# A change to a kernel

A Trainium2 kernel in raw Bass. Each change is traced through the code before it is run; then its result is given, and at the end why.

## The inputs

From the reference program:

~~~python
D_MODEL = 1024
BATCH = 1
SEQ = 2048
DEPTH = 1
N_MIXERS = 2
N_LRU = (DEPTH + N_MIXERS - 1) // N_MIXERS
N_SSD = DEPTH // N_MIXERS
CONV_W = 4
EPS = 1e-6
LRU_WIDTH = D_MODEL
LRU_HEADS = 8
LRU_BLOCK = LRU_WIDTH // LRU_HEADS
LRU_C = 8.0
SSD_D_INNER = 2 * D_MODEL
SSD_HEAD_DIM = 64
SSD_HEADS = SSD_D_INNER // SSD_HEAD_DIM
SSD_GROUPS = 4
SSD_HPG = SSD_HEADS // SSD_GROUPS
SSD_STATE = 128
SSD_CHUNK = 128
SSD_CONV_DIM = SSD_D_INNER + 2 * SSD_GROUPS * SSD_STATE
SSD_IN_DIM = SSD_D_INNER + SSD_CONV_DIM + SSD_HEADS
N_EXPERTS = 16
N_EXPERT_GROUPS = 4
EXPERTS_PER_GROUP = N_EXPERTS // N_EXPERT_GROUPS
TOP_K = 2
D_EXPERT = D_MODEL // 4
kernel_name = "hybrid_rglru_ssd_grouped_moe_adaln"
~~~

The reference program's inputs, by name, type and shape:

~~~text
x: float32 [1, 2048, 1024]
c: float32 [1, 1024]
ada_w: float32 [1, 1024, 6144]
ada_b: float32 [1, 6144]
norm1_g: float32 [1, 1024]
norm2_g: float32 [1, 1024]
lru_w_in: float32 [1, 1024, 2048]
lru_conv_w: float32 [1, 4, 1024]
lru_conv_b: float32 [1, 1024]
lru_wa: float32 [1, 8, 128, 128]
lru_ba: float32 [1, 1024]
lru_wx: float32 [1, 8, 128, 128]
lru_bx: float32 [1, 1024]
lru_lambda: float32 [1, 1024]
lru_w_out: float32 [1, 1024, 1024]
ssd_w_in: float32 [0, 1024, 5152]
ssd_conv_w: float32 [0, 4, 3072]
ssd_conv_b: float32 [0, 3072]
ssd_dt_bias: float32 [0, 32]
ssd_a_log: float32 [0, 32]
ssd_d: float32 [0, 32]
ssd_norm_g: float32 [0, 2048]
ssd_w_out: float32 [0, 2048, 1024]
router_w: float32 [1024, 16]
router_b: float32 [16]
moe_w_gate: float32 [1, 16, 1024, 256]
moe_w_up: float32 [1, 16, 1024, 256]
moe_w_down: float32 [1, 16, 256, 1024]
final_norm_g: float32 [1024]
~~~

## The kernel

This version passes the check below. Parts that the changes do not touch are left out, as marked.

~~~python
import concourse.bass as bass
from concourse import mybir
from contextlib import ExitStack
F32 = mybir.dt.float32
F32R = mybir.dt.float32r
I32 = mybir.dt.int32
ALU = mybir.AluOpType
ACT = mybir.ActivationFunctionType
AX = mybir.AxisListType
ds = bass.ds
P = 128
D = 1024
S = 2048
KD = D // P
NT = S // P
NB = 512
EPS = 1e-6
LRU_C = 8.0
CONV = 4
HALF = S // 2
E = 16
# ... lines 22 to 24 left out
TOPK = 2
MAXB = S * TOPK // P + E
LEAD = 3
WE = KD * 2 * FE + FE // P * D
def at_least(it, k):
    return not isinstance(it, int) or it >= k
# ... lines 31 to 44 left out
def norm_and_transpose(nc, sem, cst, io, hT_hi, hT_lo, cond, pre):
    ctx = ExitStack()
    with ctx:
        sb = lambda n, s, d=F32: ctx.enter_context(nc.sbuf_tensor(n, s, d))
        ps = lambda n, s: ctx.enter_context(nc.psum_tensor(n, s, F32))
        KQ, AB, XB = 2, 4, 4
# ... lines 51 to 56 left out
        xt = sb("n_x", [P, XB, D])
        hn = sb("n_hn", [P, XB, D])
        ssq, std, rstd = sb("n_ssq", [P, XB]), sb("n_std", [P, XB]), sb("n_rstd", [P, XB])
# ... lines 60 to 64 left out
        x_in = [sem(f"x_in{u}") for u in range(XB)]
# ... lines 66 to 75 left out
        def _(sp):
# ... lines 77 to 87 left out
            def load(it, u):
                if not at_least(it, 1):
                    return
                if at_least(it, XB):
                    sp.wait_ge(scaled, it - (XB - 1))
                sp.dma_start(xt[:, u], io["x"][0, ds(it * P, P), :]).then_inc(x_in[u], 16)
            pipelined(sp, NT, XB, [(load, 0)], XB)
            col = lambda a: a.rearrange("(j p) -> p j", p=P)
            with nc.allow_non_contiguous_dma(reason="small vectors by channel"):
                for dst, src in ((pre["lam"][:], "lru_lambda"), (pre["cb"][:], "lru_conv_b"),
                                 (pre["gb"][:, 0], "lru_ba"), (pre["gb"][:, 1], "lru_bx")):
                    sp.dma_start(dst, col(io[src][0]), allow_slow_non_contiguous=True).then_inc(vec_in, 16)
                for w in range(CONV):
                    sp.dma_start(pre["cw"][:, :, w], col(io["lru_conv_w"][0, w]), allow_slow_non_contiguous=True)\
# ... lines 102 to 105 left out
        def _(act):
            act.wait_ge(c_in, 16)
            nc.scalar.activation(cth[:], ct[:], ACT.Tanh, scale=0.5).then_inc(cth_ready, 1)
            def squares(it, u):
                act.wait_ge(x_in[u], it * 4 + 16 - u * 4)
                if at_least(it, XB):
                    act.wait_ge(rstd_ready, it - (XB - 1))
                nc.scalar.activation(junk[:], xt[:, u], ACT.Square, accum_out=ssq[:, u:u + 1]).then_inc(ssq_ready, 1)
                act.wait_ge(ssq_ready, it + 1)
                nc.scalar.activation(std[:, u:u + 1], ssq[:, u:u + 1], ACT.Sqrt, scale=1.0 / D,
                                     bias=cst["eps"][:]).then_inc(std_ready, 1)
            def high(it, u):
                act.wait_ge(turned, it + 1)
                act.nop(nofuse=True)
                nc.scalar.activation(hT_hi[:, :, ds(it * P, P)], pt[u % 2][:].rearrange("p (k n) -> p k n", k=KD),
                                     ACT.Copy).then_inc(hi_ready, 1)
            pipelined(act, NT, XB, [(squares, 0), (high, 3)], XB)
        @block.vector
        def _(dve):
# ... lines 125 to 159 left out
            def scale(it, u):
                dve.wait_ge(std_ready, it + 1)
                if at_least(it, XB):
                    dve.wait_ge(turned, it - (XB - 1))
# ... lines 164 to 167 left out
            def low(it, u):
                dve.wait_ge(hi_ready, it + 1)
                nc.vector.tensor_tensor(hT_lo[:, :, ds(it * P, P)], pt[u % 2][:].rearrange("p (k n) -> p k n", k=KD),
                                        hT_hi[:, :, ds(it * P, P)].bitcast(F32), ALU.subtract).then_inc(lo_ready, 1)
            pipelined(dve, NT, XB, [(scale, 0), (low, 3)], XB)
        @block.gpsimd
        def _(pool):
# ... lines 175 to 178 left out
            pipelined(pool, NT, XB, [(shift, 0)], XB)
        @block.tensor
        def _(pe):
            for n in range(NCH):
# ... lines 183 to 185 left out
                nc.tensor.matmul(pm[n % 2][:], cst["ones"][:], acc[:, n % 2, :], start=True, stop=True).then_inc(summed, 1)
            def turn(it, u):
# ... lines 188 to 190 left out
                for k in range(KD):
                    last = nc.tensor.transpose(pt[u % 2][:, k * P:(k + 1) * P], hn[:, u, k * P:(k + 1) * P], cst["ident"][:])
                last.then_inc(turned, 1)
            pipelined(pe, NT, XB, [(turn, 0)], XB)
def lru(nc, sem, cst, io, hT_hi, hT_lo, cond, pre, y_dram, mod_dram):
    ctx = ExitStack()
    with ctx:
        sb = lambda n, s, d=F32: ctx.enter_context(nc.sbuf_tensor(n, s, d))
        ps = lambda n, s: ctx.enter_context(nc.psum_tensor(n, s, F32))
        raw = {"x": pre["raw_x"], "g": sb("raw_g", [P, KD, P])}
        whi = {"x": sb("wx_hi", [P, KD, P], F32R), "g": sb("wg_hi", [P, KD, P], F32R)}
        wlo = {"x": sb("wx_lo", [P, KD, P], F32R), "g": sb("wg_lo", [P, KD, P], F32R)}
        gw = sb("gate_w", [P, 2, P])
        gwh, gwl = sb("gate_w_hi", [P, 2, P], F32R), sb("gate_w_lo", [P, 2, P], F32R)
        cw, cb, gb, dec = [pre[n] for n in ("cw", "cb", "gb", "dec")]
        sp_t = sb("sp_t", [P, 6, KD])
        xu = sb("xu", [P, 2, CONV - 1 + NB])
        zero = sb("zero3", [P, CONV - 1])
        XB, TR, TI, A, T, M, GE = [sb(n, [P, HALF]) for n in ("XB", "TR", "TI", "A", "T", "M", "GE")]
        XBh, XBl = sb("XBh", [P, NB], F32R), sb("XBl", [P, NB], F32R)
        carry = sb("carry", [P, 1])
        stg = sb("stg", [P, 2, KD // 4, NB])
        mtmp = sb("mtmp", [P, NB])
        macc = sb("macc", [P, NB])
        px = [ps("px0", [P, NB]), ps("px1", [P, NB])]
        pg = [ps("pg0", [P, NB]), ps("pg1", [P, NB])]
        pr, pi = ps("pr", [P, NB]), ps("pi", [P, NB])
        pmod = ps("pmod", [P, NB])
        mrow = sb("mod_row", [1, NB])
        raw_in = {"x": pre["raw_x_in"], "g": sem("raw_g_in")}
        hi_done = {"x": sem("wx_hi_done"), "g": sem("wg_hi_done")}
        lo_done = {"x": sem("wx_lo_done"), "g": sem("wg_lo_done")}
        gw_in = sem("gw_in")
        vec_in, s_a, s_b = pre["vec_in"], sem("sp_a"), sem("sp_b")
        gw_hi_done, gw_lo_done, xbh_done, xbl_done = [sem(n) for n in ("gw_hi_done", "gw_lo_done", "xbh_done", "xbl_done")]
        x_mm, g_mm, gate_mm = sem("x_mm"), sem("g_mm"), sem("gate_mm")
        xu_ready, halo_ready, tap0, tap1, tap2, conv = [sem(n) for n in
                                                       ("xu_ready", "halo_ready", "tap0", "tap1", "tap2", "conv")]
        tr_ready, ti_ready, a_ready, sq_ready, m_ready = [sem(n) for n in
                                                          ("tr_ready", "ti_ready", "a_ready", "sq_ready", "m_ready")]
        root_ready, ix_ready, b_ready, scan_ready, carried, gelu, y_ready, y_out = [sem(n) for n in
                          ("root_ready", "ix_ready", "b_ready", "scan_ready", "carried", "gelu", "y_ready", "y_out")]
        stg_in = [sem("stg_in0"), sem("stg_in1")]
        mt, ma, mo = sem("mod_tmp"), sem("mod_acc"), sem("mod_out")
        msum, bias_in, mrow_ready = sem("mod_sum"), sem("mod_bias_in"), sem("mod_row_ready")
# ... lines 236 to 239 left out
        NH = HALF // NB
        TH = HALF // P
# ... lines 242 to 248 left out
        def _(sp):
            def load_gate(j):
                sp.nop(nofuse=True)
                sp.dma_start(raw["g"][:], w_v[:, :, ds(j * P, P)]).then_inc(raw_in["g"], 16)
            def load_gw(j):
                sp.nop(nofuse=True)
                sp.dma_start(gw[:, 0], io["lru_wa"][0, ds(j, 1)].rearrange("o i q -> (o i) q")).then_inc(gw_in, 16)
                sp.dma_start(gw[:, 1], io["lru_wx"][0, ds(j, 1)].rearrange("o i q -> (o i) q")).then_inc(gw_in, 16)
            def store_y(j, h):
                sp.wait_ge(y_ready, 2 * j + h + 1)
                sp.nop(nofuse=True)
                sp.dma_start(y_v[:, ds(j, 1), h * TH:(h + 1) * TH, :].rearrange("p o t n -> p (o t) n"),
                             M[:].rearrange("p (t n) -> p t n", n=P)).then_inc(y_out, 16)
            def body(j, last):
                if not last:
                    sp.wait_ge(lo_done["x"], j + 1)
                    sp.dma_start(raw["x"][:], w_v[:, :, ds(j * P + (D + P), P)]).then_inc(raw_in["x"], 16)
                    sp.wait_ge(lo_done["g"], j + 1)
                    load_gate(j + 1)
                    sp.wait_ge(gw_lo_done, j + 1)
# ... lines 269 to 275 left out
            def load_bias(m):
                sp.nop(nofuse=True)
                sp.dma_start(mrow[:], io["ada_b"][0:1, ds(m * NB + 2 * D, NB)]).then_inc(bias_in, 16)
            def store_mod(m):
                sp.wait_ge(mrow_ready, m + 1)
                sp.nop(nofuse=True)
# ... lines 282 to 284 left out
            load_gw(0)
            load_bias(0)
            channels(sp, body)
            store_y(KD - 1, 1)
            store_mod(KD - 1)
            sp.wait_ge(y_out, 16 * 2 * KD)
        @block.scalar
        def _(act):
            act.wait_ge(raw_in["x"], 16)
            nc.scalar.activation(whi["x"][:], raw["x"][:], ACT.Copy).then_inc(hi_done["x"], 1)
            act.wait_ge(vec_in, 16 * (4 + CONV))
            nc.scalar.activation(sp_t[:, 0], pre["lam"][:], ACT.Abs).then_inc(s_a, 1)
            act.wait_ge(s_a, 1)
            nc.scalar.activation(sp_t[:, 1], sp_t[:, 0], ACT.Exp, scale=-1.0).then_inc(s_a, 1)
            act.wait_ge(s_b, 1)
# ... lines 300 to 373 stand in the diff
            nc.vector.memset(zero[:], 0.0).then_inc(zeroed, 1)
            dve.wait_ge(hi_done["x"], 1)
            nc.vector.tensor_tensor(wlo["x"][:], raw["x"][:], whi["x"][:].bitcast(F32), ALU.subtract).then_inc(lo_done["x"], 1)
            dve.wait_ge(s_a, 2)
            nc.vector.tensor_scalar(sp_t[:, 2], sp_t[:, 1], 1.0, None, ALU.add).then_inc(s_b, 1)
            dve.wait_ge(s_b, 1)
            nc.vector.tensor_scalar(sp_t[:, 4], sp_t[:, 2], -1.0, None, ALU.add).then_inc(s_b, 1)
            dve.wait_ge(s_b, 2)
            nc.vector.tensor_scalar(sp_t[:, 5], sp_t[:, 4], 0.0, None, ALU.is_equal).then_inc(s_b, 1)
            dve.wait_ge(s_b, 3)
            dve.wait_ge(s_a, 3)
            nc.vector.tensor_tensor(sp_t[:, 3], sp_t[:, 3], sp_t[:, 5], ALU.add).then_inc(s_b, 1)
            nc.vector.tensor_tensor(sp_t[:, 4], sp_t[:, 4], sp_t[:, 5], ALU.add).then_inc(s_b, 1)
            dve.wait_ge(s_b, 5)
            nc.vector.tensor_tensor(sp_t[:, 3], sp_t[:, 3], sp_t[:, 1], ALU.mult).then_inc(s_b, 1)
            nc.vector.reciprocal(sp_t[:, 5], sp_t[:, 4]).then_inc(s_b, 1)
            dve.wait_ge(s_b, 7)
            nc.vector.tensor_tensor(sp_t[:, 3], sp_t[:, 3], sp_t[:, 5], ALU.mult).then_inc(s_b, 1)
            nc.vector.tensor_scalar(sp_t[:, 0], pre["lam"][:], -1.0, 0.0, ALU.mult, ALU.max).then_inc(s_b, 1)
            dve.wait_ge(s_b, 9)
            nc.vector.tensor_tensor(sp_t[:, 3], sp_t[:, 3], sp_t[:, 0], ALU.add).then_inc(s_b, 1)
            dve.wait_ge(s_b, 10)
            nc.vector.tensor_scalar(pre["dec"][:, 0], sp_t[:, 3], LRU_C / 2, None, ALU.mult).then_inc(s_b, 1)
            nc.vector.tensor_scalar(pre["dec"][:, 1], sp_t[:, 3], -LRU_C / 2, None, ALU.mult).then_inc(s_b, 1)
            nc.vector.tensor_scalar(pre["gb"][:], pre["gb"][:], 0.5, None, ALU.mult).then_inc(s_b, 1)
            def finish(hh):
                dve.wait_ge(carried, hh)
                dve.wait_ge(gelu, hh * NH)
                nc.vector.tensor_tensor(M[:], M[:], GE[:], ALU.mult).then_inc(y_ready, 1)
            def mod_row(m):
# ... lines 404 to 457 stand in the diff
            KH = KD // 4
            NM = 4 * D // NB
            def load(m, q):
                pool.dma_start(stg[:, q % 2], ada_v[:, q * KH:(q + 1) * KH, ds(m * NB + 2 * D, NB)])\
                    .then_inc(stg_in[q % 2], 16)
            load(0, 0)
            load(0, 1)
            def body(m, last):
                for k in range(KD):
                    q = k // KH
                    if k % KH == 0:
                        pool.wait_ge(stg_in[q % 2], m * 32 + 16 * (q // 2 + 1))
                    if k == 0:
                        if at_least(m, 1):
                            pool.wait_ge(msum, m)
                        pool.nop(nofuse=True)
                        nc.gpsimd.tensor_scalar(macc[:], stg[:, q % 2, k % KH], cond[:, k:k + 1], 0.0, ALU.mult, ALU.add).then_inc(ma, 1)
                        continue
                    pool.wait_ge(ma, m * KD + k)
                    pool.nop(nofuse=True)
                    nc.gpsimd.tensor_scalar(mtmp[:], stg[:, q % 2, k % KH], cond[:, k:k + 1], 0.0, ALU.mult, ALU.add).then_inc(mt, 1)
                    pool.wait_ge(mt, m * (KD - 1) + k)
                    nc.gpsimd.tensor_tensor(macc[:], macc[:], mtmp[:], ALU.add).then_inc(ma, 1)
                    if k % KH == KH - 1:
                        pool.wait_ge(ma, m * KD + k + 1)
                        if q < 2:
                            load(m, q + 2)
                        elif not last:
# ... lines 486 to 491 left out
        def _(pe):
            def project(br, dst, tok, ks=range(KD)):
                for k in ks:
                    cols = slice(tok, tok + NB)
                    nc.tensor.matmul(dst[:], whi[br][:, k], hT_hi[:, k, cols], start=(k == 0), stop=False)
                    nc.tensor.matmul(dst[:], whi[br][:, k], hT_lo[:, k, cols], start=False, stop=False)
                    last = nc.tensor.matmul(dst[:], wlo[br][:, k], hT_hi[:, k, cols], start=False, stop=(k == KD - 1))
                return last
            def body(j, last):
                def gates(h, n):
                    c = (2 * j + h) * NH + n
                    if h == 0 and n == 0:
                        pe.wait_ge(gw_lo_done, j + 1)
                    pe.wait_ge(xbl_done, c + 1)
                    if at_least(j, 1) or c >= 1:
                        pe.wait_ge(ti_ready, c)
                    for g, dst in ((0, pr), (1, pi)):
                        nc.tensor.matmul(dst[:], gwh[:, g], XBh[:], start=True, stop=False)
# ... lines 510 to 515 stand in the diff
                        pe.wait_ge(lo_done["x"], j + 1)
                    for n in range(NH):
# ... lines 518 to 539 stand in the diff
    with ctx:
        sb = lambda n, s, d=F32: ctx.enter_context(nc.sbuf_tensor(n, s, d))
        ps = lambda n, s: ctx.enter_context(nc.psum_tensor(n, s, F32))
        wr = x2[:, NT - KD:NT, :]
        g1row, sh2, sc2 = sb("g1row", [P, D]), sb("sh2", [P, D]), sb("sc2", [P, D])
        rw = sb("router_w", [P, KD, E])
        rb = sb("router_b", [P, E])
        wo_hi, wo_lo = sb("wo_hi", [P, KD, D], F32R), sb("wo_lo", [P, KD, D], F32R)
        yt, xr = sb("b_yt", [P, 2, D]), sb("b_xr", [P, 2, D])
        yh = [sb(f"b_yh{u}", [P, D], F32R) for u in range(2)]
        yl = [sb(f"b_yl{u}", [P, D], F32R) for u in range(2)]
        hn = sb("b_hn", [P, 2, D])
        hT = sb("b_hT", [P, D])
        gain = hT
        ssq, std, rstd = sb("b_ssq", [P, 2]), sb("b_std", [P, 2]), sb("b_rstd", [P, 2])
# ... lines 555 to 567 left out
        last_tile = lambda it: isinstance(it, int) and it == NT - 1
# ... lines 569 to 597 left out
        def _(act):
            def high(it, u):
# ... lines 600 to 602 left out
                nc.scalar.activation(yh[u][:], yt[:, u], ACT.Copy).then_inc(yhi, 1)
                if not at_least(it, 1):
                    for k in range(KD):
                        act.wait_ge(wr_in[k], 16)
                        nc.scalar.activation(wo_hi[:, k], wr[:, k], ACT.Copy).then_inc(wo_h, 1)
            def squares(it, u):
# ... lines 609 to 611 left out
                act.nop(nofuse=True)
                nc.scalar.activation(hn[:, u], x2[:, ds(it, 1)].rearrange("p o n -> p (o n)"), ACT.Square,
                                     accum_out=ssq[:, u:u + 1]).then_inc(sqd, 1)
                act.wait_ge(sqd, it + 1)
                nc.scalar.activation(std[:, u:u + 1], ssq[:, u:u + 1], ACT.Sqrt, scale=1.0 / D,
                                     bias=cst["eps"][:]).then_inc(stdd, 1)
# ... lines 618 to 622 left out
            def evacuate(it, u):
# ... lines 624 to 626 left out
                nc.scalar.activation(hT[:], pt[:], ACT.Copy).then_inc(hT_ready, 1)
            pipelined(act, NT, 6, [(high, 0), (squares_free, 2), (evacuate, 4)])
        @block.vector
        def _(dve):
            def low(it, u):
# ... lines 632 to 634 left out
                nc.vector.tensor_tensor(yl[u][:], yt[:, u], yh[u][:].bitcast(F32), ALU.subtract).then_inc(ylo, 1)
                if not at_least(it, 1):
                    for k in range(KD):
                        dve.wait_ge(wo_h, k + 1)
                        nc.vector.tensor_tensor(wo_lo[:, k], wr[:, k], wo_hi[:, k].bitcast(F32), ALU.subtract)\
# ... lines 640 to 665 left out
            def bias(it, u):
# ... lines 667 to 669 left out
            pipelined(dve, NT, 6, [(low, 0), (gate, 1), (norm, 2), (bias, 4)])
# ... lines 671 to 686 left out
        def _(pe):
            def main(it, u, half):
# ... lines 689 to 698 left out
                for k, h in products:
# ... lines 700 to 704 left out
                    last = nc.tensor.matmul(po[u][:, cols], yl[u][:, tok], wo_hi[:, k, cols], start=False, stop=(k == KD - 1))
                if half == 1 or not at_least(it, 1):
                    last.then_inc(mm, 1)
            def turn(it, u):
# ... lines 709 to 711 left out
                for k in range(KD):
                    last = nc.tensor.transpose(pt[:, k * P:(k + 1) * P], hn[:, u, k * P:(k + 1) * P], cst["ident"][:])
                last.then_inc(turned, 1)
            def route(it, u):
# ... lines 716 to 718 left out
                for k in range(KD):
                    last = nc.tensor.matmul(pl[:, 0:E], hT[:, k * P:(k + 1) * P], rw[:, k], start=(k == 0), stop=(k == KD - 1))
                last.then_inc(routed, 1)
# ... lines 722 to 727 left out
def load_quarter(sp, io, w, e, q):
    raw, arrived = w["raw"][:, q % 2, :], w["in"][q]
    KQ = QW // (2 * FE)
    src = lambda t: io[t][0, ds(e, 1)].rearrange("o (k p) f -> p (o k) f", p=P)
    if q < 3:
        ks = slice(q * KQ, min((q + 1) * KQ, KD))
        nk = ks.stop - ks.start
        dst = raw[:, 0:nk * 2 * FE].rearrange("p (k a f) -> p k a f", k=nk, a=2)
# ... lines 736 to 738 left out
    if q == 2:
        sp.dma_start(raw[:, nk * 2 * FE:], down[:, 0, 0:QW - nk * 2 * FE]).then_inc(arrived, 16)
    if q == 3:
        sp.dma_start(raw[:, 0:NB], down[:, 0, NB:D]).then_inc(arrived, 16)
        sp.dma_start(raw[:, NB:], down[:, 1]).then_inc(arrived, 16)
def dispatch(nc, sem, cst, io, logits, tab, w, yslot_dram, g2row):
    ctx = ExitStack()
    with ctx:
        sb = lambda n, s, d=F32: ctx.enter_context(nc.sbuf_tensor(n, s, d))
        ps = lambda n, s: ctx.enter_context(nc.psum_tensor(n, s, F32))
# ... lines 749 to 754 left out
        gates = sb("d_gates", [P, TOPK, NT])
# ... lines 756 to 758 left out
        cnt, nblk, ends, start, ones_e = [sb(n, [P, E]) for n in ("cnt", "nblk", "ends", "start", "ones_e")]
        first, sole, second, flag = [sb(n, [P, MAXB]) for n in ("d_first", "d_sole", "d_second", "d_flag")]
# ... lines 761 to 781 left out
        gate2 = gates[:].rearrange("p c t -> p (c t)")
# ... lines 783 to 786 left out
        def _(pool):
# ... lines 788 to 803 left out
            for q in range(NQ):
                cols = slice(q * QW, (q + 1) * QW)
                pool.wait_ge(w["hi_done"], q + 1)
                nc.gpsimd.tensor_tensor(w["lo"][:, cols], w["raw"][:, q % 2], w["hi"][:, cols].bitcast(F32),
                                        ALU.subtract).then_inc(w["lo_done"][q % 2], 1)
# ... lines 809 to 817 left out
        def _(sp):
            for q in range(NQ):
                if q >= 2:
                    sp.wait_ge(w["lo_done"][q % 2], q // 2)
                load_quarter(sp, io, w, 0, q)
            for q in range(2):
                sp.wait_ge(w["lo_done"][q % 2], 2)
                load_quarter(sp, io, w, 1, q)
            sp.wait_ge(ends_ready, 1)
            used = sp.value_load(tab["ends"][0:1, E - 1:E], min_val=E, max_val=MAXB)
# ... lines 828 to 831 left out
            sp.nop(nofuse=True)
        @block.scalar
        def _(act):
            act.wait_ge(exp_in, 1)
            nc.scalar.activation(prob[:], work[:], ACT.Exp).then_inc(exp_out, 1)
            for q in range(NQ):
                cols = slice(q * QW, (q + 1) * QW)
                act.wait_ge(w["in"][q], 16 * QLOADS[q])
                nc.scalar.activation(w["hi"][:, cols], w["raw"][:, q % 2], ACT.Copy).then_inc(w["hi_done"], 1)
        @block.vector
        def _(dve):
# ... lines 843 to 849 left out
            v.tensor_tensor(work[:], logits[:], wide(mx[:], E), ALU.subtract).then_inc(exp_in, 1)
# ... lines 851 to 885 left out
            done(v.tensor_tensor(gates[:, 0], m1[:], vm[:], ALU.mult))
            done(v.tensor_tensor(gates[:, 1], m2[:], vm[:], ALU.mult))
# ... lines 888 to 896 left out
            done(v.tensor_tensor_scan(ends[:], ones_e[:], nblk[:], 0.0, ALU.mult, ALU.add))
            done(v.tensor_tensor(start[:], ends[:], nblk[:], ALU.subtract))
            done(v.scalar_tensor_tensor(upto[:], wide(start[:], NT), float(P), upto[:], ALU.mult, ALU.add))
            done(v.tensor_tensor(upto[:], upto[:], by_expert.rearrange("p (e t) -> p e t", t=NT), ALU.subtract))
# ... lines 901 to 911 left out
            done(v.tensor_copy(tab["ends"][:], ends[:]))
            done(v.tensor_scalar(tab["unused"][:], ends[:, E - 1:E], -1.0, float(MAXB + 1), ALU.mult, ALU.add))
            v.tensor_scalar(tab["blocks_less"][:], ends[:, E - 1:E], -float(LEAD), None, ALU.add).then_inc(ends_ready, 1)
# ... lines 915 to 926 left out
            done(v.tensor_tensor(cmpb, wide(block_no[:], E), row(ends[:], MAXB), ALU.is_ge))
# ... lines 928 to 934 left out
            v.memset(first[:, 0:1], 1.0).then_inc(dve_done, 1)
            v.memset(second[:], 0.0).then_inc(dve_done, 1)
            n[0] += 2
            done(v.tensor_tensor(first[:, 1:], eb[:, 1:], eb[:, 0:MAXB - 1], ALU.subtract))
            done(v.tensor_scalar(flag[:], eb[:], float(E - 1), None, ALU.is_lt))
            done(v.tensor_tensor(sole[:, 0:MAXB - 1], first[:, 0:MAXB - 1], first[:, 1:], ALU.mult))
            factors(5)
            done(v.tensor_scalar(par[:], first[:], -1.0, 1.0, ALU.mult, ALU.add))
            done(v.tensor_tensor(second[:, 1:], first[:, 0:MAXB - 1], par[:, 1:], ALU.mult))
# ... lines 944 to 946 left out
            done(v.tensor_tensor(tab["split0"][:], first[:], flag[:], ALU.mult))
            done(v.tensor_tensor(par[:], first[:], block_no[:], ALU.mult))
            factors(7)
            done(v.tensor_tensor_scan(sole[:], ones_b[:], par[:], 1.0, ALU.mult, ALU.max))
            done(v.tensor_copy(tab["before"][:], sole[:]))
# ... lines 952 to 956 left out
        def _(pe):
# ... lines 958 to 961 left out
            nc.tensor.matmul(ptot[:, 0:NT * E], cst["ones"][:], m2d, start=True, stop=True).then_inc(ranked, 1)
# ... lines 963 to 970 left out
def experts(nc, sem, cst, io, tab, w, hn2_dram, yslot_dram, g2row):
    ctx = ExitStack()
    with ctx:
        sb = lambda n, s, d=F32: ctx.enter_context(nc.sbuf_tensor(n, s, d))
        ps = lambda n, s: ctx.enter_context(nc.psum_tensor(n, s, F32))
# ... lines 976 to 986 left out
        d_mm, y_ready, y_out = sem("d_mm"), sem("ey_ready"), sem("ey_out")
        KF = FE // P
# ... lines 989 to 994 left out
        def _(sp):
            for q in range(2, NQ):
                sp.wait_ge(w["lo_done"][q % 2], 3)
                load_quarter(sp, io, w, 1, q)
            with sp.Fori(2, E) as e:
                for q in range(NQ):
                    sp.wait_ge(w["lo_done"][q % 2], 2 * e + q // 2)
                    load_quarter(sp, io, w, e, q)
        def low_w(eng, tensor_tensor, b, odd, dues=None):
            for part in range(2):
                due = dues[part] if dues else per_block(eng, f"split{part}", b, 0, 1)
                with eng.If(due == 1):
# ... lines 1007 to 1009 left out
                    eng.wait_ge(w["hi_done"], NQ * e + (q + 1))
                    eng.nop(nofuse=True)
                    tensor_tensor(w["lo"][:, ds(off + q * QW, QW)], w["raw"][:, q % 2],
                                  w["hi"][:, ds(off + q * QW, QW)].bitcast(F32),
                                  ALU.subtract).then_inc(w["lo_done"][odd], 1)
# ... lines 1015 to 1036 left out
        def _(act):
            nless = blocks_less(act)
            def tanh(b):
                act.wait_ge(gu_mm, b + 1)
                nc.scalar.activation(th[:], gu[:, 0:FE], ACT.Tanh, scale=0.5).then_inc(th_ready, 1)
            def high_x(b):
                act.wait_ge(turned, b + 1)
                for h in range(2):
                    cols = slice(h * HX, (h + 1) * HX)
                    nc.scalar.activation(xh[:, cols], tp[:, cols], ACT.Copy).then_inc(xh_ready, 1)
            def high_a(b):
                act.wait_ge(av_turned, b + 1)
                nc.scalar.activation(ah[:], pa[:, 0:FE], ACT.Copy).then_inc(ah_ready, 1)
            def high_w(b, first=False):
                for part in range(2):
                    due = per_block(act, f"split{part}", b, 0, 1)
                    with act.If(due == 1):
                        e = per_block(act, "expert1", b, 1, E - 1)
                        off = per_block(act, "woff_next", b, 0, WE)
                        if not first:
                            before = per_block(act, "before", b, 1, MAXB)
                            act.wait_ge(d_mm, before)
                        for q in (2 * part, 2 * part + 1):
                            act.wait_ge(w["in"][q], (e + 1) * (16 * QLOADS[q]))
                            act.nop(nofuse=True)
                            nc.scalar.activation(w["hi"][:, ds(off + q * QW, QW)], w["raw"][:, q % 2],
                                                 ACT.Copy).then_inc(w["hi_done"], 1)
            def store(b):
                act.wait_ge(y_ready, b + 1)
                act.dma_start(yslot_dram[ds(b * P, P), :], ysb[:]).then_inc(y_out, 16)
# ... lines 1067 to 1087 left out
            act.wait_ge(y_out, (nless + LEAD) * 16)
            act.nop(nofuse=True)
        @block.vector
        def _(dve):
# ... lines 1092 to 1103 left out
            def low_a(b):
                dve.wait_ge(ah_ready, b + 1)
                nc.vector.tensor_tensor(al[:], pa[:, 0:FE], ah[:].bitcast(F32), ALU.subtract).then_inc(al_ready, 1)
            def y_scaled(b, first=False):
                dve.wait_ge(d_mm, b + 1)
                if not first:
                    dve.wait_ge(y_out, b * 16)
                nc.vector.scalar_tensor_tensor(ysb[:], pd[:], tab["slot_gate"][:, ds(b, 1)], g2row[:],
                                               ALU.mult, ALU.mult).then_inc(y_ready, 1)
# ... lines 1113 to 1135 left out
        def _(pe):
            nless = blocks_less(pe)
            def turn(b):
                pe.wait_ge(gathered, (b + 1) * 16)
                for k in range(KD):
                    last = nc.tensor.transpose(tp[:, k * P:(k + 1) * P], xg[:, k * P:(k + 1) * P], cst["ident"][:])
                last.then_inc(turned, 1)
            def gate_up(b, first=False, turn_before=False):
# ... lines 1144 to 1147 left out
                for k in range(KD):
                    if k * 2 * FE % QW == 0:
                        q = k * 2 * FE // QW
                        pe.wait_ge(w["lo_done"][q % 2], e * 2 + (q // 2 + 1))
# ... lines 1152 to 1159 left out
                    last = nc.tensor.matmul(gu[:], xl[:, tok], hi, start=False, stop=(k == KD - 1))
                last.then_inc(gu_mm, 1)
            def turn_act(b):
                pe.wait_ge(av_ready, b + 1)
                for k in range(KF):
                    last = nc.tensor.transpose(pa[:, k * P:(k + 1) * P], av[:, k * P:(k + 1) * P], cst["ident"][:])
                last.then_inc(av_turned, 1)
            def down(b, first=False):
                e = per_block(pe, "expert", b, 0, E - 1)
                off = per_block(pe, "woff", b, 0, WE)
                pe.wait_ge(w["lo_done"][1], e * 2 + 2)
                pe.wait_ge(al_ready, b + 1)
                if not first:
                    pe.wait_ge(y_ready, b)
                for half in range(D // NB):
                    dst = pd[:, half * NB:(half + 1) * NB]
                    for k in range(KF):
# ... lines 1177 to 1180 left out
                        last = nc.tensor.matmul(dst, al[:, tok], hi, start=False, stop=(k == KF - 1))
                last.then_inc(d_mm, 1)
# ... lines 1183 to 1198 left out
def combine(nc, sem, cst, io, tab, x2, yslot_dram, out):
    ctx = ExitStack()
    with ctx:
        sb = lambda n, s, d=F32: ctx.enter_context(nc.sbuf_tensor(n, s, d))
        ps = lambda n, s: ctx.enter_context(nc.psum_tensor(n, s, F32))
# ... lines 1204 to 1238 left out
        def _(act):
            def squares(it, u):
# ... lines 1241 to 1244 left out
                nc.scalar.activation(junk[:], tile(it), ACT.Square, accum_out=ssq[:, u:u + 1]).then_inc(sqd, 1)
                act.wait_ge(sqd, it + 1)
                nc.scalar.activation(std[:, u:u + 1], ssq[:, u:u + 1], ACT.Sqrt, scale=1.0 / D,
                                     bias=cst["eps"][:]).then_inc(stdd, 1)
# ... lines 1249 to 1266 left out
def build(nc, io, out):
    ctx = ExitStack()
    with ctx:
        sb = lambda n, s, d=F32: ctx.enter_context(nc.sbuf_tensor(n, s, d))
        sem = lambda n: ctx.enter_context(nc.semaphore(n))
        cst = {"ident": sb("ident", [P, P]), "ones": sb("ones", [P, P]), "eps": sb("eps", [P, 1])}
# ... lines 1273 to 1287 left out
        with nc.sbuf_tensor("hT_hi", [P, KD, S], F32R) as hT_hi, nc.sbuf_tensor("hT_lo", [P, KD, S], F32R) as hT_lo:
            with nc.sbuf_tensor("raw_x", [P, KD, P], F32) as raw_x, nc.sbuf_tensor("conv_w", [P, KD, CONV], F32) as cw, \
                    nc.sbuf_tensor("conv_b", [P, KD], F32) as cb, nc.sbuf_tensor("gate_b", [P, 2, KD], F32) as gb, \
                    nc.sbuf_tensor("lam", [P, KD], F32) as lam, nc.sbuf_tensor("decay", [P, 2, KD], F32) as dec:
# ... lines 1292 to 1301 left out
               "before": sb("t_before", [P, MAXB], I32), "split0": sb("t_split0", [P, MAXB], I32), "split1": sb("t_split1", [P, MAXB], I32),
               "slot_token": sb("t_slot_token", [P, MAXB], I32), "slot_gate": sb("t_slot_gate", [P, MAXB])}
        yslot_dram = nc.dram_tensor("yslot_scratch", ((MAXB + 1) * P, D), F32, kind="Internal").ap()
        with nc.sbuf_tensor("w_hi", [P, 2 * WE], F32R) as w_hi, nc.sbuf_tensor("w_lo", [P, 2 * WE], F32R) as w_lo, \
                nc.sbuf_tensor("w_raw", [P, 2, QW], F32) as w_raw:
            w = {"hi": w_hi, "lo": w_lo, "raw": w_raw, "in": [sem(f"raw_in{q}") for q in range(NQ)],
                 "hi_done": sem("w_hi_done"), "lo_done": [sem("w_lo_done0"), sem("w_lo_done1")]}
# ... lines 1309 to 1329 left out
~~~

## The check

Each version is built for the chip and then run in the instruction-level simulator with its race detector on. The run must end, and the outputs must be finite and agree with the reference within bounds. A version can fail by a data race, a semaphore race, a deadlock, NaN or inf, wrong values, a read of memory that it has not written, or a refusal by the build. The simulator fills memory that was never written with NaN and refuses most reads of bytes that still belong to an earlier tile.

## Change 1, to the kernel above

~~~diff
--- before.py
+++ after.py
@@ -300,74 +300,104 @@
             nc.scalar.activation(sp_t[:, 3], sp_t[:, 2], ACT.Ln).then_inc(s_a, 1)
             act.wait_ge(zeroed, 1)
             nc.scalar.activation(xu[:, 0, 0:CONV - 1], zero[:], ACT.Copy).then_inc(halo_ready, 1)
+            def convert(br, j):
+                act.wait_ge(raw_in[br], 16 * (j + 1))
+                nc.scalar.activation(whi[br][:], raw[br][:], ACT.Copy).then_inc(hi_done[br], 1)
+            def gates_out(c, n, j):
+                act.wait_ge(gate_mm, c + 1)
+                act.nop(nofuse=True)
+                nc.scalar.activation(TR[:, n * NB:(n + 1) * NB], pr[:], ACT.Tanh, scale=0.5,
+                                     bias=gb[:, 0, ds(j, 1)]).then_inc(tr_ready, 1)
+                act.nop(nofuse=True)
+                nc.scalar.activation(TI[:, n * NB:(n + 1) * NB], pi[:], ACT.Tanh, scale=0.5,
+                                     bias=gb[:, 1, ds(j, 1)]).then_inc(ti_ready, 1)
+            def decay(hh, j, first):
+                act.wait_ge(tr_ready, (hh + 1) * NH)
+                if not first:
+                    act.wait_ge(scan_ready, hh)
+                act.nop(nofuse=True)
+                nc.scalar.activation(T[:], TR[:], ACT.Tanh, scale=dec[:, 0, ds(j, 1)], bias=dec[:, 0, ds(j, 1)])
+                act.nop(nofuse=True)
+                nc.scalar.activation(A[:], TR[:], ACT.Exp, scale=dec[:, 1, ds(j, 1)], bias=dec[:, 1, ds(j, 1)])\
+                    .then_inc(a_ready, 1)
+                act.wait_ge(a_ready, hh + 1)
+                if not first:
+                    act.wait_ge(y_out, 16 * hh)
+                nc.scalar.activation(M[:], A[:], ACT.Square).then_inc(sq_ready, 1)
+            def gelus(hh, first):
+                for n in range(NH):
+                    act.wait_ge(g_mm, hh * NH + n + 1)
+                    if n == 0 and not first:
+                        act.wait_ge(y_ready, hh)
+                    nc.scalar.activation(GE[:, n * NB:(n + 1) * NB], pg[n][:], ACT.Gelu_apprx_tanh).then_inc(gelu, 1)
+            def root(hh):
+                act.wait_ge(m_ready, hh + 1)
+                nc.scalar.activation(M[:], T[:], ACT.Sqrt, scale=0.25).then_inc(root_ready, 1)
+            def branch(j, hh, n, begins, ends):
+                c = hh * NH + n
+                act.wait_ge(x_mm, c + 1)
+                if not (begins and c < 2):
+                    act.wait_ge(conv, c - 1)
+                nc.scalar.activation(xu[:, n, CONV - 1:], px[n][:], ACT.Copy).then_inc(xu_ready, 1)
+                act.wait_ge(xu_ready, c + 1)
+                act.wait_ge(halo_ready, c + 1)
+                if n == 0 and not (begins and c == 0):
+                    act.wait_ge(ix_ready, hh)
+                act.nop(nofuse=True)
+                nc.scalar.activation(XB[:, n * NB:(n + 1) * NB], xu[:, n, 0:NB], ACT.Identity,
+                                     scale=cw[:, ds(j, 1), 0], bias=cb[:, ds(j, 1)]).then_inc(tap0, 1)
+            def halo(c, n, ends_channel):
+                if not (isinstance(c, int) and c == 0):
+                    act.wait_ge(conv, c)
+                tail = zero[:] if ends_channel else xu[:, n, NB:]
+                nc.scalar.activation(xu[:, 1 - n, 0:CONV - 1], tail, ACT.Copy).then_inc(halo_ready, 1)
+            def high_xb(c, n):
+                act.wait_ge(conv, c + 1)
+                if not (isinstance(c, int) and c == 0):
+                    act.wait_ge(gate_mm, c)
+                nc.scalar.activation(XBh[:], XB[:, n * NB:(n + 1) * NB], ACT.Copy).then_inc(xbh_done, 1)
             def body(j, last):
+                begins = not at_least(j, 1)
                 for h in range(2):
                     hh = 2 * j + h
-                    for n in range(NH):
-                        c = hh * NH + n
-                        act.wait_ge(x_mm, c + 1)
-                        if at_least(j, 1) or c >= 2:
-                            act.wait_ge(conv, c - 1)
-                        nc.scalar.activation(xu[:, n, CONV - 1:], px[n][:], ACT.Copy).then_inc(xu_ready, 1)
-                        act.wait_ge(xu_ready, c + 1)
-                        act.wait_ge(halo_ready, c + 1)
-                        if n == 0 and (at_least(j, 1) or h):
-                            act.wait_ge(ix_ready, hh)
-                        act.nop(nofuse=True)
-                        nc.scalar.activation(XB[:, n * NB:(n + 1) * NB], xu[:, n, 0:NB], ACT.Identity,
-                                             scale=cw[:, ds(j, 1), 0], bias=cb[:, ds(j, 1)]).then_inc(tap0, 1)
-                        if at_least(j, 1) or c >= 1:
-                            act.wait_ge(conv, c)
-                        tail = zero[:] if h == 1 and n == NH - 1 else xu[:, n, NB:]
-                        if not (last and h == 1 and n == NH - 1):
-                            nc.scalar.activation(xu[:, 1 - n, 0:CONV - 1], tail, ACT.Copy).then_inc(halo_ready, 1)
-                        if h == 0 and n == 0:
-                            act.wait_ge(raw_in["g"], 16 * (j + 1))
-                            if at_least(j, 1):
-                                act.wait_ge(g_mm, 4 * j)
-                            nc.scalar.activation(whi["g"][:], raw["g"][:], ACT.Copy).then_inc(hi_done["g"], 1)
-                            act.wait_ge(gw_in, 32 * (j + 1))
-                            if at_least(j, 1):
-                                act.wait_ge(gate_mm, 4 * j)
-                            nc.scalar.activation(gwh[:], gw[:], ACT.Copy).then_inc(gw_hi_done, 1)
-                        if h == 1 and n == NH - 1 and not last:
-                            act.wait_ge(raw_in["x"], 16 * (j + 2))
-                            nc.scalar.activation(whi["x"][:], raw["x"][:], ACT.Copy).then_inc(hi_done["x"], 1)
-                        act.wait_ge(conv, c + 1)
-                        if at_least(j, 1) or c >= 1:
-                            act.wait_ge(gate_mm, c)
-                        nc.scalar.activation(XBh[:], XB[:, n * NB:(n + 1) * NB], ACT.Copy).then_inc(xbh_done, 1)
-                    if h == 0 and not at_least(j, 1):
+                    c = hh * NH
+                    before = not (begins and h == 0)
+                    jp = j if h == 1 else j - 1
+                    if h == 0:
+                        if not begins:
+                            act.wait_ge(g_mm, 4 * j)
+                        convert("g", j)
+                    if before:
+                        gates_out(c - 1, 1, jp)
+                    if h == 0:
+                        act.wait_ge(gw_in, 32 * (j + 1))
+                        if not begins:
+                            act.wait_ge(gate_mm, 4 * j)
+                        nc.scalar.activation(gwh[:], gw[:], ACT.Copy).then_inc(gw_hi_done, 1)
+                    if before:
+                        decay(hh - 1, jp, begins and h == 1)
+                        gelus(hh - 1, begins and h == 1)
+                    branch(j, hh, 0, begins, last)
+                    halo(c, 0, False)
+                    if before:
+                        root(hh - 1)
+                    high_xb(c, 0)
+                    branch(j, hh, 1, begins, last)
+                    if not (last and h == 1):
+                        halo(c + 1, 1, h == 1)
+                    if h == 1 and not last:
+                        convert("x", j + 1)
+                    if h == 0 and begins:
                         act.wait_ge(s_b, 13)
-                    for n in range(NH):
-                        c = hh * NH + n
-                        act.wait_ge(gate_mm, c + 1)
-                        if n == 0 and (at_least(j, 1) or h):
-                            act.wait_ge(b_ready, hh)
-                        act.nop(nofuse=True)
-                        nc.scalar.activation(TR[:, n * NB:(n + 1) * NB], pr[:], ACT.Tanh, scale=0.5,
-                                             bias=gb[:, 0, ds(j, 1)]).then_inc(tr_ready, 1)
-                        act.nop(nofuse=True)
-                        nc.scalar.activation(TI[:, n * NB:(n + 1) * NB], pi[:], ACT.Tanh, scale=0.5,
-                                             bias=gb[:, 1, ds(j, 1)]).then_inc(ti_ready, 1)
-                    act.wait_ge(tr_ready, (hh + 1) * NH)
-                    if at_least(j, 1) or h:
-                        act.wait_ge(scan_ready, hh)
-                        act.wait_ge(y_out, 16 * hh)
-                    act.nop(nofuse=True)
-                    nc.scalar.activation(T[:], TR[:], ACT.Tanh, scale=dec[:, 0, ds(j, 1)], bias=dec[:, 0, ds(j, 1)])
-                    act.nop(nofuse=True)
-                    nc.scalar.activation(A[:], TR[:], ACT.Exp, scale=dec[:, 1, ds(j, 1)], bias=dec[:, 1, ds(j, 1)])\
-                        .then_inc(a_ready, 1)
-                    act.wait_ge(a_ready, hh + 1)
-                    nc.scalar.activation(M[:], A[:], ACT.Square).then_inc(sq_ready, 1)
-                    act.wait_ge(m_ready, hh + 1)
-                    nc.scalar.activation(M[:], T[:], ACT.Sqrt, scale=0.25).then_inc(root_ready, 1)
-                    for n in range(NH):
-                        act.wait_ge(g_mm, hh * NH + n + 1)
-                        if n == 0 and (at_least(j, 1) or h):
-                            act.wait_ge(y_ready, hh)
-                        nc.scalar.activation(GE[:, n * NB:(n + 1) * NB], pg[n][:], ACT.Gelu_apprx_tanh).then_inc(gelu, 1)
+                    if before:
+                        act.wait_ge(b_ready, hh)
+                    gates_out(c, 0, j)
+                    high_xb(c + 1, 1)
+                if last:
+                    gates_out(4 * KD - 1, 1, j)
+                    decay(2 * KD - 1, j, False)
+                    gelus(2 * KD - 1, False)
+                    root(2 * KD - 1)
             channels(act, body)
         @block.vector
         def _(dve):
@@ -404,54 +434,77 @@
                 dve.wait_ge(msum, m + 1)
                 dve.wait_ge(bias_in, m * 16 + 16)
                 nc.vector.tensor_tensor(mrow[:], pmod[0:1, :], mrow[:], ALU.add).then_inc(mrow_ready, 1)
+            def gated_input(hh):
+                dve.wait_ge(ti_ready, (hh + 1) * NH)
+                dve.wait_ge(conv, (hh + 1) * NH)
+                nc.vector.scalar_tensor_tensor(TI[:], TI[:], 1.0, XB[:], ALU.add, ALU.mult).then_inc(ix_ready, 1)
+            def root_arg(hh):
+                dve.wait_ge(sq_ready, hh + 1)
+                nc.vector.scalar_tensor_tensor(T[:], M[:], 1.0, T[:], ALU.add, ALU.mult).then_inc(m_ready, 1)
+            def scan_input(hh):
+                dve.wait_ge(root_ready, hh + 1)
+                dve.wait_ge(ix_ready, hh + 1)
+                nc.vector.tensor_tensor(TI[:], TI[:], M[:], ALU.mult).then_inc(b_ready, 1)
+            def scan(hh, starts, first):
+                dve.wait_ge(b_ready, hh + 1)
+                if not first:
+                    dve.wait_ge(carried, hh)
+                nc.vector.tensor_tensor_scan(M[:], A[:], TI[:], 0.0 if starts else carry[:], ALU.mult, ALU.add)\
+                    .then_inc(scan_ready, 1)
+                dve.wait_ge(scan_ready, hh + 1)
+                nc.vector.tensor_copy(carry[:], M[:, HALF - 1:HALF]).then_inc(carried, 1)
+            def taps(j, c, n):
+                xb = XB[:, n * NB:(n + 1) * NB]
+                dve.wait_ge(tap0, c + 1)
+                for w, before, done in ((1, None, tap1), (2, tap1, tap2), (3, tap2, conv)):
+                    if before is not None:
+                        dve.wait_ge(before, c + 1)
+                    nc.vector.scalar_tensor_tensor(xb, xu[:, n, w:w + NB], cw[:, ds(j, 1), w], xb,
+                                                   ALU.mult, ALU.add).then_inc(done, 1)
+            def low_xb(c, n):
+                dve.wait_ge(xbh_done, c + 1)
+                if not (isinstance(c, int) and c == 0):
+                    dve.wait_ge(gate_mm, c)
+                nc.vector.tensor_tensor(XBl[:], XB[:, n * NB:(n + 1) * NB], XBh[:].bitcast(F32), ALU.subtract).then_inc(xbl_done, 1)
             def body(j, last):
+                begins = not at_least(j, 1)
                 for h in range(2):
                     hh = 2 * j + h
-                    for n in range(NH):
-                        c = hh * NH + n
-                        xb = XB[:, n * NB:(n + 1) * NB]
-                        dve.wait_ge(tap0, c + 1)
-                        for w, before, done in ((1, None, tap1), (2, tap1, tap2), (3, tap2, conv)):
-                            if before is not None:
-                                dve.wait_ge(before, c + 1)
-                            nc.vector.scalar_tensor_tensor(xb, xu[:, n, w:w + NB], cw[:, ds(j, 1), w], xb,
-                                                           ALU.mult, ALU.add).then_inc(done, 1)
-                        if h == 0 and n == 0:
-                            dve.wait_ge(hi_done["g"], j + 1)
-                            nc.vector.tensor_tensor(wlo["g"][:], raw["g"][:], whi["g"][:].bitcast(F32), ALU.subtract)\
-                                .then_inc(lo_done["g"], 1)
-                            dve.wait_ge(gw_hi_done, j + 1)
-                            nc.vector.tensor_tensor(gwl[:], gw[:], gwh[:].bitcast(F32), ALU.subtract).then_inc(gw_lo_done, 1)
-                        if h == 1 and n == NH - 1 and not last:
-                            dve.wait_ge(hi_done["x"], j + 2)
-                            nc.vector.tensor_tensor(wlo["x"][:], raw["x"][:], whi["x"][:].bitcast(F32), ALU.subtract)\
-                                .then_inc(lo_done["x"], 1)
-                        dve.wait_ge(xbh_done, c + 1)
-                        if at_least(j, 1) or c >= 1:
-                            dve.wait_ge(gate_mm, c)
-                        nc.vector.tensor_tensor(XBl[:], xb, XBh[:].bitcast(F32), ALU.subtract).then_inc(xbl_done, 1)
-                        if n == 0 and (at_least(j, 1) or h):
-                            finish(hh)
-                        if n == 0 and h == 0 and at_least(j, 1):
-                            mod_row(j - 1)
-                    dve.wait_ge(ti_ready, (hh + 1) * NH)
-                    dve.wait_ge(conv, (hh + 1) * NH)
-                    nc.vector.scalar_tensor_tensor(TI[:], TI[:], 1.0, XB[:], ALU.add, ALU.mult).then_inc(ix_ready, 1)
-                    dve.wait_ge(sq_ready, hh + 1)
-                    nc.vector.scalar_tensor_tensor(T[:], M[:], 1.0, T[:], ALU.add, ALU.mult).then_inc(m_ready, 1)
-                    dve.wait_ge(root_ready, hh + 1)
-                    dve.wait_ge(ix_ready, hh + 1)
-                    nc.vector.tensor_tensor(TI[:], TI[:], M[:], ALU.mult).then_inc(b_ready, 1)
-                    dve.wait_ge(b_ready, hh + 1)
-                    if at_least(j, 1) or h:
-                        dve.wait_ge(carried, hh)
-                    nc.vector.tensor_tensor_scan(M[:], A[:], TI[:], 0.0 if h == 0 else carry[:], ALU.mult, ALU.add)\
-                        .then_inc(scan_ready, 1)
-                    dve.wait_ge(scan_ready, hh + 1)
-                    nc.vector.tensor_copy(carry[:], M[:, HALF - 1:HALF]).then_inc(carried, 1)
+                    c = hh * NH
+                    before = not (begins and h == 0)
+                    if h == 0:
+                        dve.wait_ge(hi_done["g"], j + 1)
+                        nc.vector.tensor_tensor(wlo["g"][:], raw["g"][:], whi["g"][:].bitcast(F32), ALU.subtract)\
+                            .then_inc(lo_done["g"], 1)
+                    if before:
+                        gated_input(hh - 1)
+                    if h == 0:
+                        dve.wait_ge(gw_hi_done, j + 1)
+                        nc.vector.tensor_tensor(gwl[:], gw[:], gwh[:].bitcast(F32), ALU.subtract).then_inc(gw_lo_done, 1)
+                    if before:
+                        root_arg(hh - 1)
+                    taps(j, c, 0)
+                    if before:
+                        scan_input(hh - 1)
+                    low_xb(c, 0)
+                    if before:
+                        scan(hh - 1, h == 1, begins and h == 1)
+                    taps(j, c + 1, 1)
+                    if h == 1 and not last:
+                        dve.wait_ge(hi_done["x"], j + 2)
+                        nc.vector.tensor_tensor(wlo["x"][:], raw["x"][:], whi["x"][:].bitcast(F32), ALU.subtract)\
+                            .then_inc(lo_done["x"], 1)
+                    low_xb(c + 1, 1)
+                    if before:
+                        finish(hh)
+                    if h == 1:
+                        mod_row(j)
             channels(dve, body)
+            gated_input(2 * KD - 1)
+            root_arg(2 * KD - 1)
+            scan_input(2 * KD - 1)
+            scan(2 * KD - 1, False, False)
             finish(2 * KD)
-            mod_row(KD - 1)
         @block.gpsimd
         def _(pool):
             ada_v = io["ada_w"][0].rearrange("(p k) n -> p k n", k=KD)
@@ -510,6 +563,11 @@
                         nc.tensor.matmul(dst[:], gwh[:, g], XBl[:], start=False, stop=False)
                         last_mm = nc.tensor.matmul(dst[:], gwl[:, g], XBh[:], start=False, stop=True)
                     last_mm.then_inc(gate_mm, 1)
+                def mod_sum():
+                    pe.wait_ge(ma, KD * j + KD)
+                    if at_least(j, 1):
+                        pe.wait_ge(mrow_ready, j)
+                    nc.tensor.matmul(pmod[:], cst["ones"][:], macc[:], start=True, stop=True).then_inc(msum, 1)
                 for h in range(2):
                     hh = 2 * j + h
                     if h == 0:
@@ -518,22 +576,15 @@
                         if at_least(j, 1) or h:
                             pe.wait_ge(xu_ready, hh * NH + n - 1)
                         project("x", px[n], (h * NH + n) * NB).then_inc(x_mm, 1)
+                    if h == 1:
+                        mod_sum()
                     if h == 0:
                         pe.wait_ge(lo_done["g"], j + 1)
                     for n in range(NH):
                         if at_least(j, 1) or h:
                             pe.wait_ge(gelu, hh * NH + n - 1)
-                        if n == 0:
-                            project("g", pg[n], (h * NH + n) * NB, range(KD // 2))
-                            gates(h, 0)
-                            project("g", pg[n], (h * NH + n) * NB, range(KD // 2, KD)).then_inc(g_mm, 1)
-                            gates(h, 1)
-                        else:
-                            project("g", pg[n], (h * NH + n) * NB).then_inc(g_mm, 1)
-                pe.wait_ge(ma, KD * j + KD)
-                if at_least(j, 1):
-                    pe.wait_ge(mrow_ready, j)
-                nc.tensor.matmul(pmod[:], cst["ones"][:], macc[:], start=True, stop=True).then_inc(msum, 1)
+                        project("g", pg[n], (h * NH + n) * NB).then_inc(g_mm, 1)
+                        gates(h, n)
             channels(pe, body)
 def out_and_norm(nc, sem, cst, io, x2, y_dram, mod_dram, hn2_dram, g2row, logits):
     ctx = ExitStack()
~~~

### Trace

1. The hunks, in order.
 - ACT: the per-channel body is split into `convert`, `gates_out`, `decay`, `gelus`, `root`, `branch`, `halo`, `high_xb`. The tail of half `hh-1` (TR, TI, T, A, M, GE) now runs inside half `hh`.
 - DVE: the same skew through `gated_input`, `root_arg`, `scan_input`, `scan`, `taps`, `low_xb`. It touches TI, T, M, XB, XBl, carry, wlo and gwl. `mod_row(j)` moves to the end of body j, and a tail follows `channels`.
 - PE, first part: `mod_sum` is made a function (pmod, macc, msum).
 - PE, second part: `mod_sum` is called at h=1 after the x projections. Each n now does a whole g projection and then `gates(h, n)`.

2. Numbers: NH = 2, c = 2·hh + n, KD = 8, so hh runs 0..15. ACT order in half hh (c = 2hh) is: gates_out(c-1), decay(hh-1), gelus(hh-1), branch(c), halo(c), root(hh-1), high_xb(c), branch(c+1), halo(c+1), gates_out(c), high_xb(c+1). DVE order is: gated_input(hh-1), root_arg(hh-1), taps(c), scan_input(hh-1), low_xb(c), scan(hh-1), taps(c+1), low_xb(c+1), finish(hh).

3. Halo and xu. Can the new order starve or overtake these buffers? The initial copy gives `halo_ready` 1, and halo(c) raises it to c+2. branch(c) waits for c+1, so the counts at c = 0, 1, 2 are 1, 2, 3. The last halo is skipped by `if not (last and h == 1)`. The xu[n] rewrite waits `conv, c - 1`, which covers taps of c-2. The halo write into the other buffer waits `conv, c`, which covers taps of c-1. This closes.

4. XB. branch with n = 0 waits `ix_ready, hh`, so gated_input(hh-1) has finished reading XB. That instruction itself waited `ti_ready, (hh + 1) * NH` in its own numbering, which needs gate_mm 2hh and therefore the last low_xb of half hh-1. XBh and XBl are each rewritten only after `gate_mm, c`. This closes.

5. Gate weights. `convert("g", j)` follows `act.wait_ge(g_mm, 4 * j)`, and gwh follows gate_mm 4j. At j = 1 that is 4 g projections and 4 gate groups, all of channel 0. wlo and gwl on DVE wait for the matching `hi_done` counts j+1. `convert("x", j + 1)` sits after branch(4j+3), which waited x_mm 4j+4. This closes.

6. T, A, M, GE. decay(hh-1) waits `scan_ready` hh-1, so the previous scan has read A. T's last reader is root(hh-2), complete before that scan through root_ready. M's Square waits y_out 16·(hh-1), the stores of halves 0..hh-2. GE waits y_ready hh-1. Half 0 takes none of these through `first`. The scan flags: at h = 1 half 2j starts at 0.0; at h = 0, and in the tail with 15, carry is used. This closes.

7. Liveness. Does PE wait on ACT in a ring? At hh = 1, PE needs gelu 1 before its first g projection. ACT supplies gelu 1 and 2 from g_mm 1 and 2, both of half 0, before branch(2). Gates for c = 3 wait ti_ready 3, which ACT raises in gates_out(2), before high_xb(3). finish(1) waits gelu 2, raised earlier in the same half. At a middle half, hh = 6, gates_out(11) needs gate_mm 12, PE's last step for half 5, which waits ti_ready 11 from gates_out(10) in half 5. The tail has gates_out(31), decay(15), gelus(15) and root(15) against the four DVE tail steps. No ring appears. Part of the SP body is left out, so the bias and mod stores cannot be checked fully; mod_row(j) needs bias j, and the printed counts admit it.

8. TI between half hh-1 and half hh. Writer: gates_out(c, 0, j) writes `TI[:, n * NB:(n + 1) * NB]` for n = 0. Earlier readers: gated_input(hh-1) and scan_input(hh-1), which rewrite TI in place, and scan(hh-1), whose `nc.vector.tensor_tensor_scan(M[:], A[:], TI[:], ...)` reads all of TI. The guard is `act.wait_ge(b_ready, hh)`. b_ready is raised by scan_input, before the scan. Does anything else hold ACT until the scan has finished?

9. Take hh = 1, c = 2. gates_out(2) also waits gate_mm 3. PE raises that after gates(1, 0), which waits xbl_done 3, gelu 1 (before its projection) and ti_ready 2. xbl_done 3 is raised by low_xb(2, 0), and DVE places that before `scan(hh - 1, h == 1, begins and h == 1)`. In the old order, low_xb(2) came after the scan and after `dve.wait_ge(scan_ready, hh + 1)`, so gate_mm 3 carried the order to ACT. That edge has gone.

10. Among the other waits on ACT before gates_out(2): branch(3) waits x_mm 4, conv 2 and halo_ready 4. halo(3) waits conv 3, from taps(2), which precede the scan. `convert("x", 1)` waits raw_in x 32, whose load waits only lo_done x 1. conv 4, the first DVE conv count after the scan, is waited for only in high_xb(3), after gates_out(2). scan_ready 1 is waited for only in decay(1), in half 2. PE's mod_sum at j = 0 waits only ma 8. No chain from scan(0) reaches the write.

11. Overlap is also physically possible. The Trainium skill's overview says that engines run in parallel and synchronize only through semaphores. With low_xb done, DVE starts the 1024-wide scan while PE runs six gate matmuls and ACT then overwrites TI[:, 0:512]. Nothing bounds the scan's start either: it follows a `carried` wait and DVE's own queue. If a run happens to place the scan first, the access pair still has no ordering edge.

12. The same pair for n = 1: gates_out(c-1, 1) in half hh writes TI[:, 512:1024]. It needs gate_mm c, hence low_xb(c-1), which DVE runs after scan(hh-2) and its scan_ready wait. That half is ordered. TR's n = 0 half is read only by ACT in decay(hh-1), ahead of `a_ready`, so it is ordered too.

13. Remaining: pmod is written after mrow_ready j, the previous mod_row having read it. macc is reused after msum m. pr and pi are reused after ti_ready c, which follows tr_ready on ACT. px and pg keep their old guards. No new operand shapes or allocations appear, so a build refusal has no foothold.

14. Weighing: the one fault found is the unordered TI write by ACT against the scan's TI read on DVE. It first occurs in half 1 and recurs in every later half, because b_ready marks the scan's input as ready rather than consumed. A race detector working from ordering is expected to report it before any wrong value is compared. Forecast: a data race on TI.

Verdict before the run: it fails with a data race (chance of passing: 7 in 100).

### Result

The version failed with a data race.

~~~text
RaceCondition: Single-core race (core 0)
WRITE(TI) without proper synchronization with prior op READ(TI) which is DVE instruction #121, but this WRITE is only synchronized with DVE instructions through #120.
Prior Instruction I-1277 : DVE TensorScalarPtr wait:S[b_ready]>=1 out=[dt.float32@M_set:[[1024, 128], [1, 1024]]] in=[dt.float32@A_set:[[1024, 128], [1, 1024]], 0, dt.float32@TI_set:[[1024, 128], [1, 1024]]] op0=AluOpType.mult reverse0=False op1=AluOpType.add reverse1=False apply_transpose=False is_tensor_scalar_addr=False is_scalar_tensor_tensor=True is_tensor_tensor_scan=True negate_second_output=False  update:S[scan_ready]++1
Current Instruction I-881 : ACT Activation out=[dt.float32@TI_set:[[1024, 128], [1, 512]]] in=[dt.float32@pi_set:[[512, 128], [1, 512]], dt.float32@gate_b_set+8:[[16, 128], [1, 1]], 0.5, 0] func=ActivationFunctionType.Tanh  update:S[ti_ready]++1
~~~

## Trying a fix

Steps 8 to 10 found it. I-1277, waiting b_ready 1, is scan(0), DVE #121; ACT I-881 is the TI Tanh of gates_out(2, 0, 0), ordered only through DVE #120. The repair waits for that scan itself: scan_ready hh in place of b_ready hh.

~~~diff
--- before.py
+++ after.py
@@ -391,5 +391,5 @@
                         act.wait_ge(s_b, 13)
                     if before:
-                        act.wait_ge(b_ready, hh)
+                        act.wait_ge(scan_ready, hh)
                     gates_out(c, 0, j)
                     high_xb(c + 1, 1)
~~~

At half hh, scan(hh-1) raises scan_ready to hh after reading TI, and it implies the old b_ready count. DVE reaches that scan after low_xb(c), which needs only high_xb(c), already issued by ACT; thus no ring forms. The n = 1 write stays ordered, and M, A, T, XB and carry recount cleanly. The main remaining risk is the left-out SP body with its y and mod stores. Chance of passing: 89 in 100.

The patched version passed the check.

The patched version passed: with `scan_ready` at hh, the simulator reported no race and no deadlock. It was not run on a chip. The patch cures the fault and gives up the overlap of `scan(hh-1)` with `gates_out(c, 0, j)`, the pr Tanh included, although that one writes only TR.

The forecast says that `low_xb(c)` "needs only high_xb(c)"; for c above 0 it also has `dve.wait_ge(gate_mm, c)`. That count comes from earlier gates, so no ring follows.

## Why change 1 failed

The deciding rule, that engines run in parallel and order only through semaphores, comes from the Trainium skill's overview. A chip could therefore let the scan read new gate values; this was not run on a chip.

In the passing kernel `b_ready` was equally weak. There the taps and `XBl` for c = 2 came after the scan and its `scan_ready` wait, so conv 3 and gate_mm 3 both carried the ordering to ACT.

The trace in hindsight. Steps 8 to 10 decided it and named the very pair reported.

Step 7, "the four DVE tail steps": five calls follow `channels(dve, body)`, `finish(2 * KD)` included.

Step 10, conv 4 "is waited for only in high_xb(3)": `halo(4)`, `branch(5)` and DVE's `gated_input(1)` also wait for 4. The two on ACT follow gates_out(2), so the finding stands. The same step's "scan_ready 1 is waited for only in decay(1)" is also too narrow: DVE itself waits for it inside `scan(0)`, before the carry copy. What DVE does after that wait reaches no ACT wait ahead of gates_out(2), so this does not order the pair either.

Step 11, the scan "follows a `carried` wait": `scan(0)` has `first` true and skips it; later scans take it.

The SP lines left out in step 7 remained open there, and the passing result of the patched version shows no fault in them in the simulator.

To carry over. When a loop is skewed so that work moves ahead of a buffer's last reader, check whether the next writer's wait is raised by that reader or by something ordered after it, or only by the producer of its input, and whether an indirect edge through another engine was doing the ordering.
